# A change to a kernel

A Trainium2 kernel in raw Bass. Each change is traced through the code before it is run; then its result is given, and at the end why.

## The inputs

From the reference program:

~~~python
D_MODEL = 1024
BATCH = 1
SEQ = 256
DEPTH = 2
HEAD_DIM = 64
FOX_HEADS = 6
DIL_KV_HEADS = 4
DIL_PATTERNS = ((128, 1), (512, 4), (2048, 16))
DIL_Q_HEADS = DIL_KV_HEADS * len(DIL_PATTERNS)
MOBA_HEADS = 6
MOBA_BLOCK = 256
MOBA_TOPK = 3
Q_BLOCK = 128
ROPE_THETA = 500000.0
ROPE_DIM = HEAD_DIM // 4
N_BRANCH = 3
D_FF = -(-(8 * D_MODEL) // (3 * 256)) * 256
LN_EPS = 1e-5
DN_ALPHA = (2 * DEPTH) ** 0.25
DN_BETA = (8 * DEPTH) ** -0.25
IN_SIZES = (FOX_HEADS * HEAD_DIM, FOX_HEADS * HEAD_DIM, FOX_HEADS * HEAD_DIM, FOX_HEADS,
            DIL_Q_HEADS * HEAD_DIM, DIL_KV_HEADS * HEAD_DIM, DIL_KV_HEADS * HEAD_DIM,
            MOBA_HEADS * HEAD_DIM, MOBA_HEADS * HEAD_DIM, MOBA_HEADS * HEAD_DIM,
            N_BRANCH * D_MODEL)
D_IN = sum(IN_SIZES)
kernel_name = 'hybrid_fox_dilated_moba_deepnorm'
_drawn_inputs = setup_inputs
def setup_inputs(seed: int = 0) -> dict:
    key = jax.random.key(seed)
    ks = jax.random.split(key, 20)
    f32 = jnp.float32
    in_scales = (1.0, 1.0, DN_BETA, 0.1, 1.0, 1.0, DN_BETA, 1.0, 1.0, DN_BETA, 1.0)
    col_scale = jnp.concatenate([jnp.full((n,), sc, f32) for n, sc in zip(IN_SIZES, in_scales)])
    wa = FOX_HEADS * HEAD_DIM
    wb = DIL_KV_HEADS * HEAD_DIM
    wc = MOBA_HEADS * HEAD_DIM
    nrm = lambda k, shp: jax.random.normal(k, shp, f32)
    return {
        'x': nrm(ks[0], (BATCH, SEQ, D_MODEL)),
        'ln_in_g': 1.0 + 0.02 * nrm(ks[1], (D_MODEL,)),
        'ln_in_b': 0.02 * nrm(ks[2], (D_MODEL,)),
        'w_in': nrm(ks[3], (DEPTH, D_MODEL, D_IN)) * D_MODEL ** -0.5 * col_scale,
        'b_f': jax.random.uniform(ks[4], (DEPTH, FOX_HEADS), f32, 2.0, 6.0),
        'w_pa': nrm(ks[5], (DEPTH, wa, D_MODEL)) * wa ** -0.5,
        'w_pb': nrm(ks[6], (DEPTH, wb, D_MODEL)) * wb ** -0.5,
        'w_pc': nrm(ks[7], (DEPTH, wc, D_MODEL)) * wc ** -0.5,
        'w_o': nrm(ks[8], (DEPTH, D_MODEL, D_MODEL)) * D_MODEL ** -0.5 * DN_BETA,
        'ln1_g': 1.0 + 0.02 * nrm(ks[9], (DEPTH, D_MODEL)),
        'ln1_b': 0.02 * nrm(ks[10], (DEPTH, D_MODEL)),
        'w_gate': nrm(ks[11], (DEPTH, D_MODEL, D_FF)) * D_MODEL ** -0.5,
        'w_up': nrm(ks[12], (DEPTH, D_MODEL, D_FF)) * D_MODEL ** -0.5,
        'w_down': nrm(ks[13], (DEPTH, D_FF, D_MODEL)) * D_FF ** -0.5 * DN_BETA,
        'ln2_g': 1.0 + 0.02 * nrm(ks[14], (DEPTH, D_MODEL)),
        'ln2_b': 0.02 * nrm(ks[15], (DEPTH, D_MODEL)),
    }
def setup_inputs(seed=0):
    import zlib
    import numpy as np
    out = dict(_drawn_inputs(seed))
    spreads = {}
    factors = {'b_f': 32.824}
    for name, (base, spread) in spreads.items():
        noise = np.random.default_rng([zlib.crc32(name.encode()), seed]).standard_normal(out[name].shape)
        drawn = base * np.exp(spread * noise) if base else spread * noise
        out[name] = __import__('jax').numpy.asarray(drawn.astype(out[name].dtype))
    for name, factor in factors.items():
        out[name] = (out[name] * factor).astype(out[name].dtype)
    return out
~~~

## The kernel

This version passes the check below. Parts that the changes do not touch are left out, as marked.

~~~python
import math
from contextlib import ExitStack
import concourse.bass as bass
from concourse import mybir
F32 = mybir.dt.float32
F32R = mybir.dt.float32r
I32 = mybir.dt.int32
ALU = mybir.AluOpType
ACT = mybir.ActivationFunctionType
P = 128
D_MODEL, SEQ, DEPTH = 1024, 256, 2
HEAD_DIM, ROPE_HALF = 64, 8
ROPE_THETA = 500000.0
FOX_HEADS, DIL_KV_HEADS, MOBA_HEADS = 6, 4, 6
DIL_PATTERNS = ((128, 1), (512, 4), (2048, 16))
GROUPS = len(DIL_PATTERNS)
D_FF = 2816
LN_EPS = 1e-5
ALPHA = (2 * DEPTH) ** 0.25
SCALE = HEAD_DIM ** -0.5
TT = SEQ // P
KT = D_MODEL // P
NW = 512
D_IN = 6662
GATE0 = D_IN - 3 * D_MODEL
BIG = 1e30
TOP = 3e38
QKV = [
    (0, 512, [("qk", 0, 0, 512)]),
    (512, 384, [("qk", 0, 4, 256), ("v", 0, 0, 128)]),
    (896, 262, [("v", 0, 128, 256), ("f", 0, 0, FOX_HEADS)]),
    (1158, 512, [("qk", 1, 0, 512)]),
    (1670, 512, [("qk", 1, 4, 512)]),
    (2182, 512, [("v", 1, 0, 256), ("qk", 2, 0, 256)]),
    (2694, 512, [("qk", 2, 2, 512)]),
    (3206, 384, [("v", 2, 0, 384)]),
]
BRANCH_KT = [3, 2, 3]
BRANCH_HEADS = [FOX_HEADS, DIL_KV_HEADS, MOBA_HEADS]
K_PAIR = [3, 6, 3]
HI_SLOTS, RAW_SLOTS = 5, 3
PAIRS = [h // 2 for h in BRANCH_HEADS]
ACT_SLOTS = [[0, 1, 2, 3], [4, 5, 6, 7]]
Y_SLOTS = [[0, 1, 2], [3, 4], [5, 0, 1]]
HELD = 3
WARM = 10
TURN_IDLE, PRODUCT_IDLE = 2, 3
SPREAD_ORDER = [(0, 0, 0, None), (0, 1, 0, None), (0, 0, 1, 0), (0, 1, 1, 0), (0, 0, 1, 1), (0, 1, 1, 1),
                (1, 0, 0, None), (1, 0, 1, None), (1, 1, 0, None), (1, 1, 1, None)]
QUARTERS = 4
STAGES = 2
FFN_CHUNKS = D_FF // 256
TURNED = 2
OTHER_PROB_T = [PAIRS[0] - 1, sum(PAIRS) - 1]
TURNED_TOGETHER = [0, 1] + [PAIRS[0] + PAIRS[1] + p for p in range(PAIRS[2])]
LATE_VALUES = [q * TT - 1 for q in OTHER_PROB_T]
def layer_pieces(layer, w):
    def rows(m, k0, nk, c0, width):
        return m[layer, k0 * P:(k0 + nk) * P, c0:c0 + width].rearrange("(k p) n -> p k n", p=P)
    out = {}
    order = []
    def piece(name, transfers, nk, cols):
        out[name] = (transfers, nk, cols)
        order.append(name)
    for c, (c0, width, _) in enumerate(QKV):
        if layer == 0 and c == 0:
            continue
        for half in range(2):
            piece(("qkv", c, half), [(rows(w["w_in"], 4 * half, 4, c0, width), 0, width)], 4, width)
    for b, name in enumerate(("w_pa", "w_pb", "w_pc")):
        for n in range(2):
            for half in range(2):
                c0 = GATE0 + b * D_MODEL + n * NW
                piece(("gate", b, n, half), [(rows(w["w_in"], 4 * half, 4, c0, NW), 0, NW)], 4, NW)
        for n in range(2):
            piece(("proj", b, n), [(rows(w[name], 0, BRANCH_KT[b], n * NW, NW), 0, NW)], BRANCH_KT[b], NW)
    for half in range(2):
        for n in range(2):
            piece(("wo", half, n), [(rows(w["w_o"], 4 * half, 4, n * NW, NW), 0, NW)], 4, NW)
    def gate_up(c):
        for half in range(2):
            piece(("gu", c, half), [(rows(w["w_gate"], 4 * half, 4, c * 256, 256), 0, 256),
                                    (rows(w["w_up"], 4 * half, 4, c * 256, 256), 256, 256)], 4, NW)
    def down(c):
        piece(("down", c), [(rows(w["w_down"], 2 * c, 2, 0, D_MODEL), 0, D_MODEL)], 2, D_MODEL)
# ... lines 86 to 95 left out
class Counts:
    def __init__(self):
        self.n = {}
    def next(self, key):
        self.n[key] = self.n.get(key, 0) + 1
        return self.n[key]
def write_plan(orders, base):
    plan = []
    count = Counts()
    gu_use = [0]
    def bank(b):
        return b, count.next(("bank", b))
    spare = [7, 6]
    dense = [0]
    def aux_bank():
        spare.append(spare.pop(0))
        return bank(spare[-1])
    def dense_bank():
        dense[0] += 1
        return bank(dense[0] % 3)
    def turn(src, buf, k0, nk, t, dst, dst_k0, ready):
        use = aux_bank()
        plan.append(("turn", src, buf, k0, nk, t, dst, dst_k0, use, ready, count.next("turn")))
        return use
# ... lines 120 to 122 left out
    def split_hi():
        i = split_next[0]
        if i < total:
            plan.append(("hi", i, release.get(i - HI_SLOTS)))
            lo_waiting.append(i)
            split_next[0] += 1
    freed = [0]
    def split_lo():
        finish_lo()
        if lo_waiting:
            plan.append(("lo", lo_waiting.pop(0), (0, 1)))
    half_split = []
    def start_lo():
        finish_lo()
        if lo_waiting:
            half_split.append(lo_waiting.pop(0))
            plan.append(("lo", half_split[0], (0,)))
    def finish_lo():
        if half_split:
            plan.append(("lo", half_split.pop(), (1,)))
    release = {}
    attending = [False]
    hi_held = [False]
    def free_hi():
        if freed[0]:
            freed[0] -= 1
            split_hi()
    ahead = [True]
    weigh_next = [lambda: False]
    def prepare(i):
        if half_split and half_split[0] <= i:
            finish_lo()
        while lo_waiting and lo_waiting[0] <= i:
            split_lo()
        if attending[0]:
            start_lo()
        elif ahead[0]:
            split_lo()
        if not hi_held[0] and not weigh_next[0]():
            free_hi()
    def mm(i, t, lhs, outs, frees, lhs_ready, full=()):
        prepare(i)
        plan.append(("mm", i, t, lhs, outs, frees and not full, lhs_ready, full))
        if frees:
            release[i] = ("filled", full[-1]) if full else ("used", count.next("used"))
            freed[0] += 1
    norm = [0]
    def statistics(srcs, times):
        plan.append(("statistics", list(srcs.items()), times, norm[0] // TT))
    def scale(t, *halves):
        if 0 in halves:
            norm[0] += 1
            norm_n[t] = norm[0]
        for nh in halves:
            plan.append(("scale", t, norm[0], nh))
    def split_to(i):
        if half_split and half_split[0] <= i:
            finish_lo()
        while lo_waiting and lo_waiting[0] <= i:
            split_lo()
    A, B, C, D, E, F = 1, 3, 4, 3, 2, 2
    def second_norm(blocks, piece0):
        if blocks == A:
            scale(1, 0)
            split_to(piece0 + D)
            scale(1, 1)
        ahead[0] = blocks > D
        if blocks == B:
            turn_x(1, 0)
        if blocks == C:
            turn_x(1, 1)
    turned = {}
    norm_n = {}
    def turn_x(t, *halves):
        for j in halves:
            turned[t, j] = turn("x", 0, 4 * j, 4, t, "act", 4 * j,
                                ("x", 2 * (norm_n[t] - 1) + j + 1))
    def turn_rows(t, *parts):
        for k0, nk, *other in parts:
            use = other[0] if other else aux_bank()
            turned.update({("first", t, k): use for k in range(k0, k0 + nk)})
            plan.append(("turn_rows", t, k0, nk, use))
    def split_rows(t):
        plan.append(("split_rows", t))
        turned[t, 0] = turned[t, 1] = ("rows", t + 1)
# ... lines 208 to 219 left out
    for layer, order in enumerate(orders):
        at = {name: base[layer] + n for n, name in enumerate(order)}
        g0 = 3 * layer
        units = [(b, p, t) for b in range(3) for p in range(PAIRS[b]) for t in range(TT)]
        stage_of = {}
        tick_at = [0]
        def weigh(d):
            d["weigh_n"] = count.next("weigh")
            plan.append(("weigh", d))
        def turn_probs(k):
            d, pair = stage_of[k], k // TT
            d["pt"] = aux_bank()
            earlier = [q for q in range(pair) if q not in OTHER_PROB_T]
            d["values_of"] = (stage_of[earlier[-1] * TT + TT - 1]
                              if d["t"] == 0 and earlier and pair not in OTHER_PROB_T else None)
            d["last"] = k == len(units) - 1
            plan.append(("turn_p", d))
        def tick():
# ... lines 238 to 255 left out
            if k < len(units):
                b, p, t = units[k]
                u = layer * len(units) + k
                joint = b != 1
                banks = stage_of[k - 1]["s"] if joint and t else [bank(4), bank(5)]
                stage_of[k] = dict(b=b, p=p, t=t, s=banks, u=u, w=(t + 1) * P, off=(t + 1) * P if joint else 0,
                                   first_n=count.next("first_of_pair") if joint and not t else 0,
                                   rows_free=stage_of[k - 2]["pt"] if joint and t and k > 1 else None,
                                   sum_n=count.next("sum") if b == 1 else 0, s2=None)
                stage_of[k]["qk"] = qk_last[b]
                plan.append(("scores", stage_of[k], g0 + b, layer))
                if b == 1 and t:
                    stage_of[k]["s2"] = [aux_bank(), aux_bank()]
                    plan.append(("scores2", stage_of[k], g0 + 1))
        def half_tick():
            k = tick_at[0] - 1
            if 0 <= k - 1 < len(units) and stage_of[k - 1]["b"] == 1:
                weigh(stage_of[k - 1])
                free_hi()
            if 0 <= k < len(units) and stage_of[k]["s2"] is not None:
                plan.append(("late_exp", stage_of[k]))
            if k - 2 == PAIRS[0] * TT - 1:
                value_products(k - 2 - TT)
                value_products(k - 2)
        def value_products(k):
            if 0 <= k < len(units) and stage_of[k]["t"] == TT - 1 and "o" not in stage_of[k]:
                d = stage_of[k]
                d["o"] = aux_bank()
                plan.append(("values", d, g0 + d["b"], count.next("values")))
                for t in range(TT):
                    y_turned[d["b"], t] = d["o"]
        qk_last = {}
# ... lines 288 to 290 left out
        def dilated_next():
            k = tick_at[0] - 1
            return mid[0] and 0 <= k - 1 < len(units) and stage_of[k - 1]["b"] == 1
        weigh_next[0] = dilated_next
        def attend(ticks):
            attending[0] = ticks and (mid[0] or tick_at[0] < len(units) + 3)
            if ticks and mid[0]:
                half_tick()
                mid[0] = False
            elif ticks and tick_at[0] < len(units) + 3:
                tick()
                mid[0] = True
            finish_lo()
        def flush():
            for entry in list(later):
                entry[0] -= 1
                if entry[0] == 0:
                    later.remove(entry)
                    entry[1]()
        def qkv_done(c, t, use):
            segs = []
            col = 0
            for kind, b, first, width in QKV[c][2]:
                segs.append((kind, b, first, col, width))
                col += width
            ev = None
            for kind, b, first, col, width in segs:
                if kind == "qk":
                    staged[0] += 1
                    ev = dict(e=staged[0], b=b, pair=first, np=width // P, t=t, rope=b > 0, g=g0 + b, col=col)
            plan.append(("spread", layer, c, t, use, segs, ev, y_turned[0, TT - 1] if c == 7 else None))
            if ev is not None:
                ev["rope_n"] = count.next("rope") if ev["rope"] else 0
                ev["use"] = use
                events.append(ev)
                ev["prev"] = events[-1 - STAGES] if len(events) > STAGES else None
                def turn_qk(ev=ev):
                    ev["bank"] = aux_bank()
                    qk_last[ev["b"]] = ev["bank"]
                    plan.append(("turn_qk", ev))
                later.append([2 if c > 2 else 1, turn_qk])
        def qkv(c, t, halves, use, frees, tick_too):
            for half in halves:
                mm(at[("qkv", c, half)], t, ("act", ACT_SLOTS[half]),
                   [(use, 0, QKV[c][1], half == 0, half == 1)], frees, turned[t, half], (use,) if half else ())
                if tick_too and not (half == 1):
                    attend(c > 3)
                    flush()
            if halves[-1] == 1:
                if (c, t) == (3, 0):
                    plan.append(("forget_sum", layer, aux_bank()))
                    finish_lo()
                    attending[0] = False
                    hi_held[0] = False
                    free_hi()
                if tick_too:
                    attend(c > 3 or t == TT - 1)
                flush()
                qkv_done(c, t, use)
        if layer == 0:
            def first_mm(t, quarter, use, blocks=(0, 1)):
                plan.append(("first_mm", t, quarter, use, {k: turned["first", t, 2 * quarter + k] for k in blocks}))
# ... lines 353 to 376 left out
            first_mm(1, 3, use0[1])
            qkv_done(0, 1, use0[1])
            split_hi()
            for t in range(TT):
                use0 = bank(2 + t)
                for half in range(2):
                    qkv(1, t, (half,), use0, t == TT - 1, False)
        else:
            for t in range(TT):
                for c in range(2):
                    use0 = bank(2 * c + t)
                    for half in range(2):
                        if t == 0:
                            second_norm(2 * c + half, at[("qkv", 0, 0)])
                        qkv(c, t, (half,), use0, t == TT - 1, False)
                if t == 0:
                    second_norm(4, 0)
        for c in range(2, len(QKV)):
            if c == 4:
                spare.append(3)
                dense[0] = 2
            use = [dense_bank() if c > 3 else bank(2 * (c % 2) + t) for t in range(TT)]
            for half in range(2):
                for t in range(TT):
                    if (c, half, t) in ((2, 1, TT - 1), (3, 1, 0)):
                        attending[0] = True
                        hi_held[0] = c == 3
                    qkv(c, t, (half,), use[t], t == TT - 1, c > 2)
            if c == 2:
                plan.append(("forget", layer, use[TT - 1]))
                finish_lo()
                attending[0] = False
        merged_done = {}
        def gates(b):
            for n in range(2):
                use = [dense_bank() for t in range(TT)]
                for half in range(2):
                    for t in range(TT):
                        mm(at[("gate", b, n, half)], t, ("act", ACT_SLOTS[half]), [(use[t], 0, NW, half == 0, half == 1)],
                           t == TT - 1, turned[t, half], (use[t],) if half else ())
                        if half:
                            plan.append(("gate", n, t, use[t], merged_done.get((n, t)) if b == 2 else None))
                        attend(True)
                        flush()
        def turn_merged(n, t):
            turned["m", n, t] = turn("merged", 0, 4 * n, 4, t, "act", 4 * n, ("merge", merged_done[n, t]))
# ... lines 423 to 458 left out
        def gu_bank():
            gu_use[0] += 1
            return bank(4 + gu_use[0] % 2)
        def gate_up(c, t, half, use, frees):
            mm(at[("gu", c, half)], t, ("act", ACT_SLOTS[half]), [(use, 0, NW, half == 0, half == 1)],
               frees, turned[t, half], (use,) if half else ())
            if half:
                hid[c, t] = use
                plan.append(("hidden", c, t, use, count.next("hid")))
        def gate_up_turned(c, j, half, use):
            i = at[("gu", c, half)]
            prepare(i)
            plan.append(("mm_turned", i, j, half, use, [turned[t, half] for t in range(TT)]))
            if j:
                release[i] = ("filled", use[1]) if half else ("used", count.next("used"))
                freed[0] += 1
            if half:
                plan.append(("hidden_turned", c, j, use, count.next("hid"), count.next("hid_turned")))
                for t in range(TT):
                    turned["h", c, t] = ("hid_lo_done", count.n["hid_turned"])
        def turn_hid(c, t):
            if c >= TURNED:
                return
            turned["h", c, t] = turn("hid", c % 2, 0, 2, t, "y", 2 * (c % 3), ("bank", hid[c, t]))
        down_use = {t: None for t in range(TT)}
        def down(c, t, frees):
            if c == 0:
                down_use[t] = [bank(2 * n + t) for n in range(2)]
            last = c == FFN_CHUNKS - 1
            mm(at[("down", c)], t, ("y", [2 * (c % 3), 2 * (c % 3) + 1]),
               [(down_use[t][n], n * NW, NW, c == 0, last) for n in range(2)],
               frees, turned["h", c, t], tuple(down_use[t]) if last else ())
# ... lines 491 to 531 left out
TABLE_COLS = P + SEQ + GROUPS * SEQ + 2 * TT * ROPE_HALF
def norm_params(d, j):
    if j == 0:
        return d["ln_in_g"], d["ln_in_b"]
    layer, second = (j - 1) // 2, (j - 1) % 2
    name = "ln2" if second else "ln1"
    return d[name + "_g"][layer], d[name + "_b"][layer]
def trunk(nc, d):
    orders, pieces, base = [], [], []
    for layer in range(DEPTH):
# ... lines 542 to 545 left out
    PLAN = write_plan(orders, base)
    with ExitStack() as ctx:
        def sb(name, shape, dtype=F32):
            return ctx.enter_context(nc.sbuf_tensor(name, shape, dtype))
        def sem(name):
            return ctx.enter_context(nc.semaphore(name))
        bank = [ctx.enter_context(nc.psum_tensor(f"bank{b}", [P, 512], F32)) for b in range(8)]
        raw = [sb(f"raw{s}", [P, 2048]) for s in range(RAW_SLOTS)]
        w_hi = [sb(f"w_hi{s}", [P, 2048], F32R) for s in range(HI_SLOTS)]
        w_lo = [sb(f"w_lo{s}", [P, 2048], F32R) for s in range(HI_SLOTS)]
        x = [sb(f"x{t}", [P, D_MODEL]) for t in range(TT)]
        act_parts = sb("act_parts", [P, KT, 2, SEQ], F32R)
        hi = {"act": act_parts[:, :, 0, :], "y": sb("y_hi", [P, 6, SEQ], F32R)}
# ... lines 559 to 561 left out
        qk_lo, qk_hi = [[parts[:, :, j, :] for parts in qk_parts] for j in range(2)]
# ... lines 563 to 572 left out
        act_fns = sb("act_fns", [P, 2048])
        act_fn = [act_fns[:, s * 512:(s + 1) * 512] for s in range(4)]
        first_raw = [(shared, act_fns)[q // 2][:, (q % 2) * 1024:(q % 2 + 1) * 1024].rearrange("p (k n) -> p k n", k=2)
                     for q in range(QUARTERS)]
        merged = [sb(f"merged{t}", [P, D_MODEL]) for t in range(TT)]
        tables = sb("tables", [P, TABLE_COLS])
        def prob_of(u, e):
            rows = prob[u["t"]][e]
            return rows[:, (u["p"] % 2) * P:] if u["b"] != 1 and u["t"] == 0 else rows
        def prob_t_of(u):
            pair = u["u"] // TT % sum(PAIRS)
            for other, place in zip(OTHER_PROB_T, (merged[0], stages)):
                if pair == other:
                    return place[:, 0:6 * P].rearrange("p (a n) -> p a n", a=3)
            return prob_t
        cum_row = sb("cum_row", [P, P + SEQ], F32R)
        pick = sb("pick", [P, FOX_HEADS], F32R)
        neg_max = sb("neg_max", [P, 8])
        denom = sb("denom", [P, 8])
# ... lines 592 to 614 left out
        col = 0
        def table(width):
            nonlocal col
            col += width
            return tables[:, col - width:col]
# ... lines 620 to 638 left out
        filled = [sem(f"filled{b}") for b in range(8)]
        drained = [sem(f"drained{b}") for b in range(8)]
        hi_done = sem("hi_done")
        lo_done = sem("lo_done")
        piece_used = sem("piece_used")
# ... lines 644 to 664 left out
        eps_ready = sem("eps_ready")
        tables_loaded = sem("tables_loaded")
        neg_abs_ready = sem("neg_abs_ready")
        log_ready = sem("log_ready")
        logf_ready = sem("logf_ready")
        logf_hi_done = sem("logf_hi_done")
        logf_lo_done = sem("logf_lo_done")
        logf_zeroed = sem("logf_zeroed")
        qk_hi_done = sem("qk_hi_done")
        cum_hi_done = sem("cum_hi_done")
        act_own = sem("act_own")
        dve_own = sem("dve_own")
        pool_own = sem("pool_own")
        out_done = sem("out_done")
        def slot_of(i, n_slots):
            return i % n_slots
        raw_count, so_far = [], [0] * RAW_SLOTS
        for i, (transfers, _, _) in enumerate(pieces):
            so_far[slot_of(i, RAW_SLOTS)] += 16 * len(transfers)
            raw_count.append((raw_full[slot_of(i, RAW_SLOTS)], so_far[slot_of(i, RAW_SLOTS)]))
        def weights(ring, i, n_rows):
            _, nk, cols = pieces[i]
            return ring[slot_of(i, n_rows)][:, 0:nk * cols]
        def wait_lo(engine, i):
            engine.wait_ge(lo_done, 2 * (i + 1))
        def source(src, buf, k, t):
            if src == "x":
                return x[t][:, k * P:(k + 1) * P]
            if src == "merged":
                return merged[t][:, k * P:(k + 1) * P]
            return act_fn[2 * buf + t][:, 256 + k * P:256 + (k + 1) * P]
        def group_view(ap, groups, width):
            return ap[:, 0:groups * width].rearrange("p (g k) -> p g k", g=groups)
        first_turns = [[step[4] for step in PLAN if step[0] == "turn_rows" and step[1] == t] for t in range(TT)]
        block = ctx.enter_context(nc.Block())
        @block.sync
        def _(sp):
            def load_gain_bias(j):
                g, b = norm_params(d, j)
                if j % 2:
                    b_pt, n_pt = last_probs
                    sp.wait_ge(filled[b_pt], n_pt)
                else:
                    sp.wait_ge(x_ready, 2 * TT * j)
                sp.dma_start(gain_bias[:, 0, :], g.partition_broadcast(P)).then_inc(gb_loaded, 16)
                sp.dma_start(gain_bias[:, 1, :], b.partition_broadcast(P)).then_inc(gb_loaded, 16)
            last_probs = None
            def load_x(t, *halves):
                for nh in halves:
                    half = slice(nh * NW, (nh + 1) * NW)
                    sp.dma_start(x[t][:, half], d["x"][t * P:(t + 1) * P, half]).then_inc(x_loaded[t][nh], 16)
            def load_first(q):
                src = d["w_in"][0, 2 * q * P:2 * (q + 1) * P, 0:NW].rearrange("(k p) n -> p k n", p=P)
                sp.dma_start(first_raw[q], src).then_inc(first_loaded[q], 16)
# ... lines 719 to 762 left out
        def _(pool):
            own = 0
            def link(ins):
                nonlocal own
                own += 1
                ins.then_inc(pool_own, 1)
                pool.wait_ge(pool_own, own)
# ... lines 770 to 775 left out
            for step in PLAN:
# ... lines 777 to 811 left out
                elif step[0] == "sum":
# ... lines 813 to 816 left out
                    pool.tensor_tensor(pr[:, :, 0:w], pr[:, :, 0:w], pr[:, :, 2 * w:3 * w],
                                       ALU.add).then_inc(summed, 1)
        @block.scalar
        def _(act):
            own = 0
            def link(ins):
                nonlocal own
                own += 1
                ins.then_inc(act_own, 1)
                act.wait_ge(act_own, own)
# ... lines 827 to 829 left out
            def load_root_table():
                act.wait_ge(eps_ready, 2)
                link(act.activation(early_root[:, :], eps[:, 0:1], ACT.Abs_reciprocal_sqrt))
            for step in PLAN:
# ... lines 834 to 836 left out
                elif kind == "hi":
                    i = step[1]
                    act.wait_ge(*raw_count[i])
                    if i >= HI_SLOTS:
# ... lines 841 to 843 left out
                        else:
                            act.wait_ge(piece_used, r)
                    act.copy(weights(w_hi, i, HI_SLOTS), weights(raw, i, RAW_SLOTS)).then_inc(hi_done, 1)
                elif kind == "turn":
                    _, src, buf, k0, nk, t, dst, dk, (b, n), _, idx = step
                    act.wait_ge(filled[b], n)
                    act.copy(hi[dst][:, dk:dk + nk, t * P:(t + 1) * P],
                             group_view(bank[b], nk, P)).then_inc(turn_hi, 1)
                elif kind == "spread":
                    _, layer, c, t, (b, n), segs, ev, last_values = step
# ... lines 854 to 860 left out
                                pb_, pn = ev["prev"]["bank"]
                                act.wait_ge(filled[pb_], pn)
                            out = stage[ev["e"] % STAGES][:, 0:width]
                        elif what == "v":
                            out = values[(3 * layer + br) % 2][:, t, first:first + width]
                        else:
                            out = f_in[:, t, :]
                        ins = act.copy(out, src)
                    ins.then_inc(drained[b], 1)
                elif kind == "turn_qk":
                    ev = step[1]
                    b, n = ev["bank"]
                    act.wait_ge(filled[b], n)
                    act.copy(qk_hi[ev["g"] % 2][:, ev["pair"]:ev["pair"] + ev["np"], ev["t"] * P:(ev["t"] + 1) * P],
                             group_view(bank[b], ev["np"], P)).then_inc(qk_hi_done, 1)
                elif kind == "forget_sum":
                    _, layer, (b, n) = step
                    act.wait_ge(filled[b], n)
                    act.copy(cum_row[:, :], bank[b][:, 0:P + SEQ]).then_inc(cum_hi_done, 1)
                elif kind == "forget":
                    _, layer, _ = step
# ... lines 882 to 905 left out
                elif kind == "turn_p":
# ... lines 907 to 912 left out
                    t = u["t"]
                    act.copy(prob_t_of(u)[:, t:2 * t + 1, :], group_view(bank[b], t + 1, 2 * P)).then_inc(drained[b], 1)
                elif kind == "weigh":
                    u = step[1]
# ... lines 917 to 924 left out
                elif kind == "values":
                    _, u, _, _ = step
                    b, n = u["o"]
                    act.wait_ge(filled[b], n)
                    act.copy(hi["y"][:, Y_SLOTS[u["b"]][u["p"]], :], bank[b][:, 0:SEQ]).then_inc(y_hi_done, 1)
                elif kind == "gate":
                    _, nh, t, (b, n), last_merge = step
# ... lines 932 to 941 left out
                elif kind == "turn_rows":
                    _, t, k0, nk, (b, n) = step
                    act.wait_ge(filled[b], n)
                    act.copy(merged[t][:, k0 * P:(k0 + nk) * P], bank[b][:, 0:nk * P]).then_inc(drained[b], 1)
                elif kind == "split_rows":
                    t = step[1]
                    for b, n in first_turns[t]:
                        act.wait_ge(drained[b], n)
                    act.copy(hi["act"][:, :, t * P:(t + 1) * P], group_view(merged[t], KT, P)).then_inc(first_hi, 1)
                elif kind == "statistics":
                    for t, _ in step[1]:
# ... lines 953 to 965 left out
                elif kind == "hidden_turned":
# ... lines 967 to 970 left out
                    act.wait_ge(hid_done, turned_n)
                    act.copy(hi["y"][:, 2 * (c % 3) + j, :], a[:, 256:512]).then_inc(hid_hi_done, 1)
        @block.vector
        def _(dve):
            own = 0
            def mark(ins):
                nonlocal own
                own += 1
                ins.then_inc(dve_own, 1)
            def settle():
                dve.wait_ge(dve_own, own)
            means = 0
            def link(ins):
                mark(ins)
                settle()
            for step in PLAN:
                kind = step[0]
                if kind == "lo":
# ... lines 989 to 992 left out
                    dve.tensor_tensor(weights(w_lo, i, HI_SLOTS)[:, cols], weights(raw, i, RAW_SLOTS)[:, cols],
                                      weights(w_hi, i, HI_SLOTS)[:, cols].bitcast(F32),
                                      ALU.subtract).then_inc(lo_done, len(parts))
                elif kind == "turn":
                    _, src, buf, k0, nk, t, dst, dk, (b, n), _, idx = step
                    dve.wait_ge(turn_hi, idx)
                    full = group_view(bank[b], nk, P)
                    dve.tensor_tensor(lo[dst][:, dk:dk + nk, t * P:(t + 1) * P], full,
                                      hi[dst][:, dk:dk + nk, t * P:(t + 1) * P].bitcast(F32),
                                      ALU.subtract).then_inc(drained[b], 1)
                elif kind == "turn_qk":
                    ev = step[1]
                    b, n = ev["bank"]
                    pairs, cols = slice(ev["pair"], ev["pair"] + ev["np"]), slice(ev["t"] * P, (ev["t"] + 1) * P)
                    dve.wait_ge(qk_hi_done, ev["e"])
                    dve.tensor_tensor(qk_lo[ev["g"] % 2][:, pairs, cols], group_view(bank[b], ev["np"], P),
                                      qk_hi[ev["g"] % 2][:, pairs, cols].bitcast(F32),
                                      ALU.subtract).then_inc(drained[b], 1)
                elif kind == "forget":
                    _, layer, (fb, fn) = step
                    dve.wait_ge(tables_loaded, 48)
                    dve.wait_ge(drained[fb], fn)
                    link(dve.tensor_tensor(f_in[:, :, :], f_in[:, :, :],
                                           f_bias[:, layer, :].unsqueeze(1).broadcast_to([P, TT, FOX_HEADS]),
                                           ALU.add))
                    dve.scalar_tensor_tensor(out=f_neg_abs[:, :, :], in0=f_in[:, :, :], scalar=-1.0, in1=f_in[:, :, :],
                                             op0=ALU.mult, op1=ALU.min).then_inc(neg_abs_ready, 1)
                    dve.wait_ge(log_ready, layer + 1)
                    link(dve.scalar_tensor_tensor(out=neg_logf[:, :, :], in0=f_in[:, :, :], scalar=0.0,
                                                  in1=f_exp[:, :, :], op0=ALU.min, op1=ALU.subtract))
                    dve.tensor_scalar(neg_logf[:, :, :], neg_logf[:, :, :], -1.0 / SCALE, None,
                                      ALU.mult).then_inc(logf_ready, 1)
                    dve.wait_ge(logf_hi_done, layer + 1)
                    at_heads = [m[:, :, :].rearrange("p t (q c) -> p t q c", q=4)[:, :, :, 0:FOX_HEADS]
                                for m in (logf_lo, logf_hi)]
                    dve.tensor_tensor(at_heads[0], neg_logf[:, :, :].unsqueeze(2).broadcast_to([P, TT, 4, FOX_HEADS]),
                                      at_heads[1].bitcast(F32), ALU.subtract).then_inc(logf_lo_done, 1)
                elif kind == "forget_sum":
                    _, layer, (b, n) = step
# ... lines 1032 to 1036 left out
                elif kind == "scores":
# ... lines 1038 to 1046 left out
                    for e, (b, n) in enumerate(u["s"]):
# ... lines 1048 to 1053 left out
                        if u["b"] == 1:
                            first = GROUPS if t == 0 else 2
                            dve.tensor_tensor_reduce(group_view(pr, GROUPS, w)[:, 0:first, :],
                                                     group_view(bank[b], first, w), dil_mask[:, 0:first, k0:SEQ],
                                                     -SCALE, TOP, ALU.add, ALU.min, nm).then_inc(drained[b], 1)
                        else:
                            dve.tensor_tensor_reduce(pr[:, 0:w], bank[b][:, u["off"]:u["off"] + w], masks[e],
# ... lines 1061 to 1079 left out
                elif kind == "values":
# ... lines 1081 to 1084 left out
                    dve.tensor_tensor(lo["y"][:, k, :], bank[b][:, 0:SEQ], hi["y"][:, k, :].bitcast(F32),
                                      ALU.subtract).then_inc(drained[b], 1)
                elif kind == "merge":
                    _, br, nh, t, (b, n) = step
# ... lines 1089 to 1175 left out
                    def centre(nh, c0, c1):
                        b, n = gain[nh]
                        dve.wait_ge(filled[b], n)
                        xh = x[t][:, nh * NW + c0:nh * NW + c1]
                        return dve.scalar_tensor_tensor(out=xh, in0=xh, scalar=mean_var[:, t, 0:1], in1=bank[b][:, c0:c1],
                                                        op0=ALU.subtract, op1=ALU.mult)
                    def complete(nh, c0, c1):
                        b, n = bias[nh]
                        dve.wait_ge(filled[b], n)
                        xh = x[t][:, nh * NW + c0:nh * NW + c1]
                        return dve.scalar_tensor_tensor(out=xh, in0=xh, scalar=rstd[:, one], in1=bank[b][:, c0:c1],
                                                        op0=ALU.mult, op1=ALU.add)
                    def correct_root():
                        dve.wait_ge(first_root, t + 1)
                        link(dve.scalar_tensor_tensor(out=newton[:, one], in0=rstd[:, one], scalar=half_var[:, one],
                                                      in1=rstd[:, one], op0=ALU.mult, op1=ALU.mult))
                        link(dve.scalar_tensor_tensor(out=rstd[:, one], in0=newton[:, one], scalar=1.5,
                                                      in1=rstd[:, one], op0=ALU.add, op1=ALU.mult))
# ... lines 1194 to 1229 left out
        def _(pe):
            def take(use):
                b, n = use
                if n > 1:
                    pe.wait_ge(drained[b], n - 1)
                return bank[b], filled[b]
            cum_use = {}
            pe.wait_ge(logf_zeroed, 2)
            def idle_passes(n):
                for _ in range(n):
                    pe.matmul(bank[0][:, 0:SEQ], logf_hi[:, 0, :], logf_lo[:, :, :].rearrange("p t n -> p (t n)"),
                              start=True, stop=True)
            for step in PLAN:
# ... lines 1243 to 1271 left out
                elif kind == "first_mm":
                    _, t, q, use, rows = step
                    pe.wait_ge(first_loaded[q], 16)
                    for k in rows:
                        at_k = 2 * q + k
                        if at_k == 0:
                            take(use)
                        pe.wait_ge(drained[rows[k][0]], rows[k][1])
                        ins = pe.matmul(bank[use[0]][:, :], merged[t][:, at_k * P:(at_k + 1) * P],
                                        first_raw[q][:, k, :], start=at_k == 0, stop=at_k == KT - 1)
                    if q == QUARTERS - 1:
                        ins.then_inc(filled[use[0]], 1)
                if kind == "mm":
                    _, i, t, (lhs, slots), outs, frees, (lb, ln), full = step
                    _, nk, cols = pieces[i]
                    pe.wait_ge({"rows": first_split, "hid_lo_done": hid_lo_done}[lb] if isinstance(lb, str)
                               else drained[lb], ln)
                    wait_lo(pe, i)
# ... lines 1290 to 1304 left out
                    if frees:
                        ins.then_inc(piece_used, 1)
                elif kind == "mm_turned":
                    _, i, j, half, use, ready = step
# ... lines 1309 to 1325 left out
                                ins = pe.matmul(out[:, :], wh[:, k, cols], act_parts[:, at_k, :, :],
                                                start=begins and k == 0, stop=ends and k == 3)
                            else:
                                ins = pe.matmul(out[:, 0:SEQ], wl[:, k, cols], hi["act"][:, at_k, :],
                                                start=begins and k == 0, stop=ends and k == 3)
                            if ends and k == 3:
                                ins.then_inc(filled[use[part][0]], 1)
                    if j and not half:
                        ins.then_inc(piece_used, 1)
                elif kind == "turn":
                    _, src, buf, k0, nk, t, dst, dk, use, (what, r), idx = step
                    if what == "bank":
                        pe.wait_ge(drained[r[0]], r[1])
                    else:
                        pe.wait_ge({"x": x_ready, "merge": merge_done}[what], r)
                    out, done = take(use)
                    for k in range(nk):
                        ins = pe.transpose(out[:, k * P:(k + 1) * P], source(src, buf, k0 + k, t), ident)
                    ins.then_inc(done, 1)
# ... lines 1345 to 1362 left out
                    for p, part in enumerate((logf_hi, logf_lo)):
                        ins = pe.matmul(out[:, SEQ:P + SEQ], part[:, 1, :], upper_r[:, 0:P], start=False, stop=p == 1)
                    ins.then_inc(done, 1)
                elif kind == "scores" and step[1]["b"] != 1:
                    u, g = step[1], step[2]
                    if u["t"]:
                        continue
                    br, pair = u["b"], u["p"]
                    qb, qn = u["qk"]
                    pe.wait_ge(drained[qb], qn)
                    if br == 0:
                        cb, cn = cum_use[step[3]]
                        pe.wait_ge(drained[cb], cn)
                    for use in u["s"]:
                        take(use)
                    passes = ((0, slice(0, 2 * P), qk_hi, None), (0, slice(P, 2 * P), qk_lo, qk_hi),
                              (1, slice(2 * P, 4 * P), qk_hi, qk_hi), (1, slice(2 * P, 4 * P), qk_hi, qk_lo),
                              (1, slice(2 * P, 4 * P), qk_lo, qk_hi))
                    for n_pass, (t, cols, a, k) in enumerate(passes):
# ... lines 1382 to 1390 left out
                    if br == 0:
                        for e, (b, n) in enumerate(u["s"]):
                            rows, h = slice(e * HEAD_DIM, (e + 1) * HEAD_DIM), 2 * pair + e
                            pe.matmul(bank[b][:, P:4 * P], pick[rows, h:h + 1].broadcast_to([HEAD_DIM, P]),
                                      cum_row[rows, :], start=False, stop=True).then_inc(filled[b], 1)
                elif kind in ("scores", "scores2"):
                    u, g = step[1], step[2]
                    pair, t, w = u["p"], u["t"], u["w"]
                    qb, qn = u["qk"]
                    pe.wait_ge(drained[qb], qn)
                    uses = u["s"] if kind == "scores" else u["s2"]
                    for use in uses:
# ... lines 1403 to 1438 left out
    row = np.arange(P)[:, None]
# ... lines 1440 to 1453 left out
_INS = ["x", "ln_in_g", "ln_in_b", "w_in", "b_f", "w_pa", "w_pb", "w_pc", "w_o", "ln1_g", "ln1_b",
        "w_gate", "w_up", "w_down", "ln2_g", "ln2_b"]
def kernel(**inputs):
# ... lines 1457 to 1470 left out
    for name, a in arrays.items():
        d[name[3:]] = nc.dram_tensor(name, a.shape, mybir.dt.from_np(a.dtype), kind="ExternalInput").ap()
    d["out"] = nc.dram_tensor("out", [SEQ, D_MODEL], F32, kind="ExternalOutput").ap()
# ... lines 1474 to 1477 left out
~~~

## The check

Each version is built for the chip and then run in the instruction-level simulator with its race detector on. The run must end, and the outputs must be finite and agree with the reference within bounds. A version can fail by a data race, a semaphore race, a deadlock, NaN or inf, wrong values, a read of memory that it has not written, or a refusal by the build. The simulator fills memory that was never written with NaN and refuses most reads of bytes that still belong to an earlier tile.

## Change 1, to the kernel above

~~~diff
--- before.py
+++ after.py
@@ -35,6 +35,11 @@
     (2694, 512, [("qk", 2, 2, 512)]),
     (3206, 384, [("v", 2, 0, 384)]),
 ]
+FORGET_VALUES = len(QKV)
+QKV.append((768, 390, [("v", 0, 0, 384), ("f", 0, 0, FOX_HEADS)]))
+FOX_BLOCKS = 6
+FOX_PIECE0_BLOCKS = 4
+FOX_GROUP = 3
 BRANCH_KT = [3, 2, 3]
 BRANCH_HEADS = [FOX_HEADS, DIL_KV_HEADS, MOBA_HEADS]
 K_PAIR = [3, 6, 3]
@@ -62,11 +67,19 @@
     def piece(name, transfers, nk, cols):
         out[name] = (transfers, nk, cols)
         order.append(name)
-    for c, (c0, width, _) in enumerate(QKV):
-        if layer == 0 and c == 0:
-            continue
+    def chunks(numbers):
+        for c in numbers:
+            c0, width, _ = QKV[c]
+            for half in range(2):
+                piece(("qkv", c, half), [(rows(w["w_in"], 4 * half, 4, c0, width), 0, width)], 4, width)
+    if layer == 0:
+        chunks(range(1, FORGET_VALUES))
+    else:
+        chunks((3, FORGET_VALUES))
         for half in range(2):
-            piece(("qkv", c, half), [(rows(w["w_in"], 4 * half, 4, c0, width), 0, width)], 4, width)
+            piece(("fox", 0, half), [(rows(w["w_in"], 4 * half, 4, 0, NW), 0, NW)], 4, NW)
+        piece(("fox", 1), [(rows(w["w_in"], 0, KT, NW, 256), 0, 256)], KT, 256)
+        chunks(range(4, FORGET_VALUES))
     for b, name in enumerate(("w_pa", "w_pb", "w_pc")):
         for n in range(2):
             for half in range(2):
@@ -262,7 +275,7 @@
                                    first_n=count.next("first_of_pair") if joint and not t else 0,
                                    rows_free=stage_of[k - 2]["pt"] if joint and t and k > 1 else None,
                                    sum_n=count.next("sum") if b == 1 else 0, s2=None)
-                stage_of[k]["qk"] = qk_last[b]
+                stage_of[k]["qk"] = ("fox", FOX_BLOCKS // 2 + p + 1) if layer and b == 0 else qk_last[b]
                 plan.append(("scores", stage_of[k], g0 + b, layer))
                 if b == 1 and t:
                     stage_of[k]["s2"] = [aux_bank(), aux_bank()]
@@ -383,15 +396,48 @@
                     qkv(1, t, (half,), use0, t == TT - 1, False)
         else:
             for t in range(TT):
-                for c in range(2):
-                    use0 = bank(2 * c + t)
+                for n, c in enumerate((3, FORGET_VALUES)):
+                    use0 = bank(2 * n + t)
+                    if (n, t) == (1, TT - 1):
+                        ahead[0] = False
                     for half in range(2):
                         if t == 0:
-                            second_norm(2 * c + half, at[("qkv", 0, 0)])
-                        qkv(c, t, (half,), use0, t == TT - 1, False)
+                            second_norm(2 * n + half, at[("qkv", 3, 0)])
+                        mm(at[("qkv", c, half)], t, ("act", ACT_SLOTS[half]),
+                           [(use0, 0, QKV[c][1], half == 0, half == 1)], t == TT - 1, turned[t, half],
+                           (use0,) if half else ())
+                    flush()
+                    qkv_done(c, t, use0)
                 if t == 0:
                     second_norm(4, 0)
-        for c in range(2, len(QKV)):
+            plan.append(("forget", layer, use0))
+            split_lo()
+            plan.append(("forget_log", layer))
+            lows = []
+            for j in range(FOX_BLOCKS):
+                use0 = bank(j % 4)
+                second = j >= FOX_PIECE0_BLOCKS
+                for half in range(2):
+                    i = at[("fox", 1)] if second else at[("fox", 0, half)]
+                    if not (second and half):
+                        prepare(i)
+                    plan.append(("fox_block", i, j, half, use0, [turned[t, half] for t in range(TT)]))
+                    if j in (FOX_PIECE0_BLOCKS - 1, FOX_BLOCKS - 1) and not (second and half == 0):
+                        release[i] = ("filled", use0) if half else ("used", count.next("used"))
+                        freed[0] += 1
+                    if half == 0 and lows:
+                        plan.append(("fox_lo", lows.pop()))
+                plan.append(("fox_sum", j, use0))
+                lows.append(j)
+                flush()
+                if j == 2:
+                    plan.append(("forget_sum", layer, aux_bank()))
+                    split_lo()
+            plan.append(("fox_lo", lows.pop()))
+            ahead[0] = True
+            attend(True)
+            split_lo()
+        for c in range(4 if layer else 2, FORGET_VALUES):
             if c == 4:
                 spare.append(3)
                 dense[0] = 2
@@ -404,6 +450,7 @@
                     qkv(c, t, (half,), use[t], t == TT - 1, c > 2)
             if c == 2:
                 plan.append(("forget", layer, use[TT - 1]))
+                plan.append(("forget_log", layer))
                 finish_lo()
                 attending[0] = False
         merged_done = {}
@@ -579,6 +626,8 @@
         def prob_of(u, e):
             rows = prob[u["t"]][e]
             return rows[:, (u["p"] % 2) * P:] if u["b"] != 1 and u["t"] == 0 else rows
+        def fox_block(j):
+            return act_fns[:, j * SEQ:(j + 1) * SEQ]
         def prob_t_of(u):
             pair = u["u"] // TT % sum(PAIRS)
             for other, place in zip(OTHER_PROB_T, (merged[0], stages)):
@@ -671,6 +720,8 @@
         logf_lo_done = sem("logf_lo_done")
         logf_zeroed = sem("logf_zeroed")
         qk_hi_done = sem("qk_hi_done")
+        fox_hi_done = sem("fox_hi_done")
+        fox_lo_done = sem("fox_lo_done")
         cum_hi_done = sem("cum_hi_done")
         act_own = sem("act_own")
         dve_own = sem("dve_own")
@@ -867,6 +918,10 @@
                             out = f_in[:, t, :]
                         ins = act.copy(out, src)
                     ins.then_inc(drained[b], 1)
+                elif kind == "fox_sum":
+                    _, j, (b, n) = step
+                    act.wait_ge(drained[b], n)
+                    act.copy(qk_hi[FOX_GROUP % 2][:, j, :], fox_block(j)).then_inc(fox_hi_done, 1)
                 elif kind == "turn_qk":
                     ev = step[1]
                     b, n = ev["bank"]
@@ -1000,6 +1055,16 @@
                     dve.tensor_tensor(lo[dst][:, dk:dk + nk, t * P:(t + 1) * P], full,
                                       hi[dst][:, dk:dk + nk, t * P:(t + 1) * P].bitcast(F32),
                                       ALU.subtract).then_inc(drained[b], 1)
+                elif kind == "fox_sum":
+                    _, j, (b, n) = step
+                    dve.wait_ge(filled[b], n)
+                    dve.tensor_reduce(fox_block(j), bank[b][:, :].rearrange("p (h n) -> p n h", h=2),
+                                      mybir.AxisListType.X, ALU.add).then_inc(drained[b], 1)
+                elif kind == "fox_lo":
+                    j = step[1]
+                    dve.wait_ge(fox_hi_done, j + 1)
+                    dve.tensor_tensor(qk_lo[FOX_GROUP % 2][:, j, :], fox_block(j),
+                                      qk_hi[FOX_GROUP % 2][:, j, :].bitcast(F32), ALU.subtract).then_inc(fox_lo_done, 1)
                 elif kind == "turn_qk":
                     ev = step[1]
                     b, n = ev["bank"]
@@ -1017,6 +1082,8 @@
                                            ALU.add))
                     dve.scalar_tensor_tensor(out=f_neg_abs[:, :, :], in0=f_in[:, :, :], scalar=-1.0, in1=f_in[:, :, :],
                                              op0=ALU.mult, op1=ALU.min).then_inc(neg_abs_ready, 1)
+                elif kind == "forget_log":
+                    layer = step[1]
                     dve.wait_ge(log_ready, layer + 1)
                     link(dve.scalar_tensor_tensor(out=neg_logf[:, :, :], in0=f_in[:, :, :], scalar=0.0,
                                                   in1=f_exp[:, :, :], op0=ALU.min, op1=ALU.subtract))
@@ -1332,6 +1399,34 @@
                                 ins.then_inc(filled[use[part][0]], 1)
                     if j and not half:
                         ins.then_inc(piece_used, 1)
+                elif kind == "fox_block":
+                    _, i, j, half, use, ready = step
+                    for b, n in ready:
+                        pe.wait_ge(drained[b], n)
+                    wait_lo(pe, i)
+                    _, nk, cols = pieces[i]
+                    wh = weights(w_hi, i, HI_SLOTS).rearrange("p (k n) -> p k n", k=nk)
+                    wl = weights(w_lo, i, HI_SLOTS).rearrange("p (k n) -> p k n", k=nk)
+                    at_j = j % FOX_PIECE0_BLOCKS
+                    block = slice(at_j * P, (at_j + 1) * P)
+                    if half == 0:
+                        take(use)
+                    out = bank[use[0]]
+                    for long in (half == 0, half == 1):
+                        for k in range(4):
+                            at_k = ACT_SLOTS[half][k]
+                            row = at_k if nk == KT else k
+                            first, final = half == 0 and k == 0, half == 1 and k == 3
+                            if long:
+                                ins = pe.matmul(out[:, :], wh[:, row, block], act_parts[:, at_k, :, :],
+                                                start=first, stop=final)
+                            else:
+                                ins = pe.matmul(out[:, 0:SEQ], wl[:, row, block], hi["act"][:, at_k, :],
+                                                start=False, stop=False)
+                    if half:
+                        ins.then_inc(filled[use[0]], 1)
+                    elif j == FOX_PIECE0_BLOCKS - 1:
+                        ins.then_inc(piece_used, 1)
                 elif kind == "turn":
                     _, src, buf, k0, nk, t, dst, dk, use, (what, r), idx = step
                     if what == "bank":
@@ -1369,7 +1464,7 @@
                         continue
                     br, pair = u["b"], u["p"]
                     qb, qn = u["qk"]
-                    pe.wait_ge(drained[qb], qn)
+                    pe.wait_ge(fox_lo_done if qb == "fox" else drained[qb], qn)
                     if br == 0:
                         cb, cn = cum_use[step[3]]
                         pe.wait_ge(drained[cb], cn)
~~~

### Trace

1. The diff, hunk by hunk.
 - `QKV` gains entry 8 (columns 768 to 1157), plus the fox constants.
 - `layer_pieces`: layer 1 orders qkv3, qkv8, fox0 (two halves), fox1, then qkv4 to qkv7.
 - `stage_of[k]["qk"]` becomes ("fox", 4+p) for layer 1, branch 0.
 - `write_plan`: new layer 1 opening with `fox_block`, `fox_sum`, `fox_lo`, `forget_log`, banks 0 to 3, and explicit `split_lo()` calls while `ahead[0] = False`. `forget_log` also follows layer 0's forget.
 - `fox_block(j)` is a view of `act_fns`; semaphores `fox_hi_done` and `fox_lo_done` are added.
 - ACT gets `fox_sum`, DVE gets `fox_sum`, `fox_lo` and `forget_log`, PE gets `fox_block` and a new scores wait.

2. Columns and shapes. Fox q is 0 to 383, k is 384 to 767, v is 768 to 1151, f is 1152 to 1157, so entry 8's width of 384+6 = 390 is right. Blocks 0..2 are q pairs and 3..5 are k pairs, which matches `K_PAIR[0] = 3`. Piece fox1 is 8·256 = 2048 columns and fits the ring. `fox_block(5)` ends at column 1536 of 2048. `FOX_GROUP % 2` is 1, and g = 3 reads index 1.

3. PSUM flags. At half 0, k = 0 the long matmul has `start=True` over all 512 columns, and every later pass has start False. Half 1 runs the short passes first and the long ones last, with stop at k = 3. Columns 0:256 hold hi·hi + lo·hi, and 256:512 hold hi·lo. The Trainium skill's PSUM page says matmuls without `first_mm` add where the bit is set, so both parts accumulate. The reduce has one PSUM input and writes fp32 to SBUF, legal for DVE. This closes.

4. Do the fox semaphores cover the scores? Pair p waits `fox_lo_done >= 4+p`. Pair 0 needs q0 and k0 (j = 3), the fourth increment; pair 2 needs the sixth. Each lo waits `fox_hi_done >= j+1`, so hi is covered. The ACT copy waits `drained[b]`, which the reduce raises.

5. Is `act_fns` still in use from layer 0? Its hidden tiles feed `y`, and layer 0's last down products wait `hid_lo_done` before the final norm. PE reaches the fox blocks only behind that norm's turned x. DVE's reduce waits `filled`, so the old readers are finished.

6. Staging. Chunk 3's first event is queued with count 2. Flushes at (n=1,t=0) and (n=0,t=1) emit its `turn_qk`; the second is emitted at fox j = 0. Each `prev` bank therefore exists before the spread that needs it. `qk_hi_done` still counts only `turn_qk` copies.

7. Forget. The final `use0` is bank 3, whose ACT spread writes `f_in` for t = 1. One lo step sits between forget and `forget_log` on DVE; its hi is earlier in the plan, so ACT has passed it. `forget_sum` follows j = 2, before the first scores.

8. Weight ring. Let b be the first layer 1 piece: b, b+1 = qkv3; b+2, b+3 = qkv8; b+4, b+5 = fox0; b+6 = fox1; b+7 = qkv4's first half. The counters give planned hi steps = initial ones + releases − `freed`. With the five `HI_SLOTS` initially filled, that is 5 + releases − `freed`. The startup count lies partly in left-out lines.

9. Entry to layer 1. The last down releases b−1, and `prepare(b)` at t = 0 plans hi b+4. `ahead` is False through t = 0; `split_to(piece0 + D)` plans lo through b+3. At t = 1:
 - `prepare(b)` plans lo b+4, and the mm frees b.
 - `prepare(b+1)`: nothing waits for lo; hi b+5 is planned.
 - `ahead[0] = False`; `prepare(b+2)` plans hi b+6 and `prepare(b+3)` hi b+7.
 - `freed` is left at 1 by b+3.
 `attending` is False here: the printed qkv and gate calls alone make 1 + 16 + 24 attends against 38 needed by 19 ticks, if all three gate branches are called.

10. Fox loop by hand.
 - Before it, `split_lo()` plans lo b+5.
 - j=0 half 0: hi b+8, whose raw slot held b+5. That lo is already planned.
 - After j=2: lo b+6.
 - j=3 half 0: frees b+4. Half 1: `prepare(b+5)` plans hi b+9 (raw slot of b+6, lo planned), then frees b+5.
 - j=4 half 0: `prepare(b+6)` plans hi b+10. Its raw slot is (b+10)%3, the slot of b+7.
 - No `lo` is planned for b+7: `ahead` is False and b+7 > b+6.
 - j=5: `fox_lo` 4, then `fox_sum` 5. After the loop: `fox_lo` 5, attend, and only then `split_lo()` for b+7.

11. Can ACT pass hi b+10? It waits `act.wait_ge(*raw_count[i])`, the load of b+10. The refill must wait for lo b+7 to read the old bytes; SP's wait is left out, but the DVE lo reads `raw`, and a passing kernel cannot refill earlier. DVE order is `fox_lo` 3, `fox_sum` 4, `fox_lo` 4, ..., lo b+7. `fox_lo` 4 waits `fox_hi_done >= 5`. The fifth increment is ACT's `fox_sum` 4, placed after hi b+10 in ACT's stream.

12. The cycle: ACT hi b+10 → SP load b+10 → DVE lo b+7 → DVE `fox_lo` 4 → ACT `fox_sum` 4 → behind ACT hi b+10. Might something defer the hi? `hi_held` was cleared in layer 0, and `dilated_next` is false with `tick_at` 0. Its release, `filled` for b+5, comes from PE at j = 3 and arrives. Only a startup that plans four hi steps instead of five would shift it: the last hi in the loop would then be b+9, whose raw slot needs only lo b+6, and the cycle would vanish.

13. Weighing. Arithmetic, PSUM flags, staging and scores waits close. The weight ring does not: with five hi slots filled, layer 1 stops at fox block 4 on every schedule. The residual doubt is the unseen startup count. The forecast is a hang.

Verdict before the run: it deadlocks (chance of passing: 32 in 100).

### Result

The version deadlocked.

~~~text
DeadlockException: Deadlock detected!
simulate(): machine quiescent with 14 timeline(s) still parked — deadlock:
  Core 0: DVE waits for ACT, ACT waits for SP, SP waits for DVE.
  Core 0: DVE is stuck at I-2683 (TensorTensor, kernel.py:1066): fox_hi_done (Sem167) is 4 and must be >= 5. ACT I-1311 (TensorCopy, kernel.py:924) would add 1, but comes 2 instructions after I-1308, where ACT is stuck; 1 more instruction would add to it.
  Core 0: ACT is stuck at I-1308 (EventSemaphore, just before kernel.py:897): raw_full1 (Sem101) is 448 and must be >= 464. SP I-248 (DMACopy, k
~~~

## Trying a fix

Step 12's cycle, set up in steps 10 and 11: DVE waits at `fox_lo` 4 (`fox_hi_done` 4, needs 5), ACT at hi b+10 (`raw_full1` 448, needs 464); SP's line is cut. Planning lo b+7 after block 3 precedes both; keeping the closing `split_lo()` covers b+8.

~~~diff
--- before.py
+++ after.py
@@ -433,4 +433,5 @@
                 if j == 2:
                     plan.append(("forget_sum", layer, aux_bank()))
+                if j in (2, FOX_PIECE0_BLOCKS - 1):
                     split_lo()
             plan.append(("fox_lo", lows.pop()))
~~~

Lo b+7 now stands before hi b+10 and needs only hi b+7, planned before the loop. DVE can free the raw slot before `fox_lo` 4. The closing `split_lo()` then takes b+8, whose hi is also planned, ahead of hi b+11. Counts stay in order and no space is added. The risk is a later fault in layer 1 that the hang hid, such as an ordering in left-out lines; a pass is likelier. Chance of passing: 82 in 100.

The patched version passed the check.

The pass fits a ring broken by the lo of b+7. It neither proves the closing `split_lo()` necessary nor shows the patched version on a chip. The patch cures the fault and keeps the change; DVE does that subtraction before `fox_lo` 3 and `fox_sum` 4, giving up a later place for it. The forecast's "Lo b+7 now [...] needs only hi b+7" and its order before hi b+11 rest on left-out lines.

## Why change 1 failed

The deciding rule comes from the code: the printed engine bodies walk `PLAN` in order, so the `lo` that lets a raw slot be refilled must not stand behind a wait that needs the refill. Before the change `ahead` stayed true after `second_norm(4, 0)`, so with no attention running each `prepare` could plan a `lo` beside its `hi`. The Trainium skill's PSUM page states that the ScalarE and VectorE queues are strict FIFO, so a chip would hang too (not run).

The trace in hindsight. The forecast of a hang was right. Steps 10 to 12 decided it and hold. Step 8 assumed five `hi` steps at startup, and step 12 kept four as an escape; the deadlock fits five. Step 11 inferred SP's wait from left-out lines, and "SP waits for DVE" confirms it. The raw slot agrees as well: the printed piece families give 69 pieces in layer 0 (14 of them `qkv`) if each is planned once, so b is 69 and b+10 is 79, and 79 % 3 is 1, as in `raw_full1`. The patched version moves only one `lo` in the fox loop ahead of block 4, and the next few follow one piece earlier; its pass bears out the ring.

To carry over. When a plan change stops or delays the `lo` splits while the `hi` splits go on, count both indices per block. For each `hi` i, check that the `lo` of i − `RAW_SLOTS` stands earlier on DVE than any wait that needs, directly or through another engine, an ACT step queued behind that `hi`.
